# A change to a kernel

A Trainium2 kernel in raw Bass. Each change is traced through the code before it is run; then its result is given, and at the end why.

## The inputs

From the reference program:

~~~python
D_MODEL = 1024
BATCH = 1
SEQ = 1024
DEPTH = 1
CHUNK = 64
Q_BLOCK = 128
DIFF_HEADS = 4
DIFF_DH = 64
DIFF_QK_W = DIFF_HEADS * 2 * DIFF_DH
DIFF_V_W = DIFF_HEADS * 2 * DIFF_DH
GLA_HEADS = 4
GLA_DK = 64
GLA_DV = 128
GLA_QK_W = GLA_HEADS * GLA_DK
GLA_V_W = GLA_HEADS * GLA_DV
GLA_RANK = 16
GLA_GATE_NORM = 16.0
IN_WIDTHS = (DIFF_QK_W, DIFF_QK_W, DIFF_V_W,
             GLA_QK_W, GLA_QK_W, GLA_V_W, GLA_V_W, GLA_RANK,
             D_MODEL, D_MODEL)
IN_WIDTH = sum(IN_WIDTHS)
N_EXPERTS = 32
TOP_K = 4
D_FF = D_MODEL
SWIGLU_LIMIT = 7.0
SWIGLU_ALPHA = 1.702
MOE_BLOCK = 128
N_MOD = 6
EPS = 1e-6
kernel_name = 'hybrid_diffattn_gla_moe_block'
_drawn_inputs = setup_inputs
def setup_inputs(seed: int = 0) -> dict:
    key = jax.random.key(seed)
    ks = jax.random.split(key, 26)
    f32 = jnp.float32
    L, D, E, F = DEPTH, D_MODEL, N_EXPERTS, D_FF
    def nrm(k, shape, scale):
        return jax.random.normal(k, shape, f32) * scale
    return {
        'x': nrm(ks[0], (BATCH, SEQ, D), 1.0),
        'c': nrm(ks[1], (BATCH, D), 1.0),
        'w_ada': nrm(ks[2], (L, D, N_MOD * D), D ** -0.5),
        'b_ada': nrm(ks[3], (L, N_MOD * D), 0.02),
        'norm1_g': 1.0 + nrm(ks[4], (L, D), 0.1),
        'w_in': nrm(ks[5], (L, D, IN_WIDTH), D ** -0.5),
        'lambda_q1': nrm(ks[6], (L, DIFF_DH), 0.1),
        'lambda_k1': nrm(ks[7], (L, DIFF_DH), 0.1),
        'lambda_q2': nrm(ks[8], (L, DIFF_DH), 0.1),
        'lambda_k2': nrm(ks[9], (L, DIFF_DH), 0.1),
        'diff_norm_g': 1.0 + nrm(ks[10], (L, 2 * DIFF_DH), 0.1),
        'w_alpha_up': nrm(ks[11], (L, GLA_RANK, GLA_QK_W), GLA_RANK ** -0.5),
        'b_alpha': nrm(ks[12], (L, GLA_QK_W), 0.1),
        'gla_norm_g': 1.0 + nrm(ks[13], (L, GLA_DV), 0.1),
        'w_branch_diff': nrm(ks[14], (L, DIFF_V_W, D), DIFF_V_W ** -0.5),
        'w_branch_gla': nrm(ks[15], (L, GLA_V_W, D), GLA_V_W ** -0.5),
        'w_out': nrm(ks[16], (L, D, D), D ** -0.5),
        'norm2_g': 1.0 + nrm(ks[17], (L, D), 0.1),
        'w_router': nrm(ks[18], (L, D, E), D ** -0.5),
        'b_router': nrm(ks[19], (L, E), 0.01),
        'w_gate_up': nrm(ks[20], (L, E, D, 2 * F), D ** -0.5),
        'b_gate_up': nrm(ks[21], (L, E, 2 * F), 0.01),
        'w_down': nrm(ks[22], (L, E, F, D), F ** -0.5),
        'b_down': nrm(ks[23], (L, E, D), 0.01),
        'final_norm_g': 1.0 + nrm(ks[24], (D,), 0.1),
    }
def setup_inputs(seed=0):
    import zlib
    import numpy as np
    out = dict(_drawn_inputs(seed))
    spreads = {}
    factors = {'lambda_q1': 125.968,
     'lambda_k2': 142.472,
     'b_gate_up': 8.0,
     'b_down': 8.0,
     'lambda_k1': 5.047}
    for name, (base, spread) in spreads.items():
        noise = np.random.default_rng([zlib.crc32(name.encode()), seed]).standard_normal(out[name].shape)
        drawn = base * np.exp(spread * noise) if base else spread * noise
        out[name] = jnp.asarray(drawn.astype(out[name].dtype))
    for name, factor in factors.items():
        out[name] = (out[name] * factor).astype(out[name].dtype)
    return out
~~~

## The kernel

This version passes the check below. Parts that the changes do not touch are left out, as marked.

~~~python
import math
from contextlib import ExitStack
import concourse.bass as bass
from concourse import mybir
F32 = mybir.dt.float32
F32R = mybir.dt.float32r
I32 = mybir.dt.int32
U32 = mybir.dt.uint32
ALU = mybir.AluOpType
ACT = mybir.ActivationFunctionType
AX = mybir.AxisListType.X
P = 128
D = 1024
SEQ = 1024
KT = D // P
NT = SEQ // P
CHUNK = 64
HEADS = 4
DH = 64
DV = 128
RANK = 16
NE = 32
TOPK = 4
FF = 1024
# ... lines 25 to 29 left out
N = 512
SLOTS = 2
GROUP = SLOTS * P
SMALL_BLOCK = P // 2
MAX_ROUNDS = 62
LIST = SEQ
NO_ROW = 8191
LIST_WORDS = 3
CH = 4
FC = FF // CH
# ... lines 40 to 43 left out
def wait_apart(eng, sem, value):
    eng.wait_ge(sem, value)
    eng.sem_inc(PASSED[0], 1)
class Count:
    def __init__(self, eng, sem, base=0):
        self.eng, self.sem, self.base, self.n = eng, sem, base, 0
    def inc(self, ins):
        self.n += 1
        return ins.then_inc(self.sem, 1)
    def wait(self):
        self.eng.wait_ge(self.sem, self.base + self.n)
    def step(self, ins):
        self.inc(ins)
# ... lines 57 to 62 stand in the diff
    return pe.matmul(out, a[1], w[0], start=False, stop=last)
def phase_modulate(nc, m):
    sem, sb = m.sem, m.scoped
    HALF = KT // 2
    TURNED = 3
    RING = 6
    C_ROWS, VEC_ROWS = KT, 2 * KT
    SMALL = C_ROWS + VEC_ROWS + KT + 2
    G_COL = C_ROWS + VEC_ROWS
    with ExitStack() as ctx:
        small = sb(ctx, "small_rows", [SMALL, P], F32)
        cols = sb(ctx, "small_columns", [P, SMALL], F32)
# ... lines 75 to 79 left out
        sq = sb(ctx, "sq0", [P, D], F32)
        st = sb(ctx, "st0", [P, 3, NT], F32)
        vec = sb(ctx, "shift_scale", [P, 2, KT], F32)
        one = sb(ctx, "one_column", [P, 1], F32)
        pt = m.psum(ctx, "pt0", [P, TURNED, SEQ])
        pv = m.psum(ctx, "pv0", [P, 2, N])
        ps = pv[:, 1, P:P + SMALL]
# ... lines 87 to 95 left out
        summed = sem("m_summed")
# ... lines 97 to 109 left out
        block = ctx.enter_context(nc.Block())
# ... lines 111 to 120 left out
        def _(sp):
            for t in range(NT):
                sp.dma_start(xt[:, t], m.x[0, t * P:(t + 1) * P, :]).then_inc(x_in[t], 16)
            w = m.w_ada.rearrange("a r (v n) -> a r v n", n=D)
            for i in range(2 * KT):
                h, k = i // KT, i % KT
                if i >= RING:
                    last = i - RING
                    pe_uses, dve_uses = counts(last + 1)
                    if on_pe(last % KT):
                        sp.wait_ge(by_pe_used, pe_uses)
                    else:
                        sp.wait_ge(part_done, dve_uses)
                sp.dma_start(piece_of(i), w[0, k * P:(k + 1) * P, 0:2, h * N:(h + 1) * N]).then_inc(wada_in[i % RING], 16)
            load_w_in(m, sp, 0, ahead_in)
            sp.wait_ge(ahead_in, 16)
# ... lines 137 to 175 left out
        def _(pool):
            pool.memset(m.ident[:], 0.0).then_inc(const_done, 1)
            pool.wait_ge(const_done, 1)
            pool.affine_select(out=m.ident[:], in_=m.ident[:], compare_op=ALU.not_equal, fill=1.0, base=0,
                               pattern=[[-1, P]], channel_multiplier=1).then_inc(const_done, 1)
            pool.memset(m.eps[:], EPS).then_inc(const_done, 1)
            pool.memset(one[:], 1.0).then_inc(const_done, 1)
# ... lines 183 to 288 left out
    sem, sb = m.sem, m.scoped
# ... lines 290 to 297 left out
        ps = m.psum(ctx, "ps1", [P, 4, N])
# ... lines 299 to 314 left out
        block = ctx.enter_context(nc.Block())
# ... lines 316 to 323 left out
        def _(pool):
            for q in range(1, CHUNKS):
                if q >= 2:
                    pool.wait_ge(lo, (q - 1) * KT)
                load_w_in(m, pool, q, raw_in[q % 2])
# ... lines 329 to 444 left out
def phase_attention(nc, m):
    sem, sb = m.sem, m.scoped
    G = 4
# ... lines 448 to 454 left out
        bias = sb(ctx, "a_bias", [P, 2, SEQ], F32)
# ... lines 456 to 461 left out
        at = sb(ctx, "a_at", [P, SEQ], F32)
        aT = sb(ctx, "a_aT", [P, SEQ], F32)
        sq = sb(ctx, "a_sq", [P, DV], F32)
        kept = sb(ctx, "a_kept", [P, 2 * NT, DV], F32)
        nrm = sb(ctx, "a_nrm", [P, 3, 2 * NT], F32)
# ... lines 467 to 475 left out
        on = at[:].rearrange("p (b j n) -> p b j n", b=2, j=G)
# ... lines 477 to 480 left out
        once_in = sem("a_once_in")
# ... lines 482 to 488 left out
        biased = sem("a_biased")
# ... lines 490 to 497 left out
        sumsq = sem("a_sumsq")
        logd = sem("a_logd")
        rstd = sem("a_rstd")
        normed = sem("a_normed")
        turned_o = sem("a_turned_o")
        hi = sem("a_hi")
        lo = sem("a_lo")
# ... lines 505 to 513 left out
        block = ctx.enter_context(nc.Block())
# ... lines 515 to 843 left out
def phase_gla(nc, m):
    sem, sb = m.sem, m.scoped
    HALF = NT // 2
# ... lines 847 to 867 left out
        sq = sb(ctx, "g_sq", [P, 2, HEADS, DV], F32)
# ... lines 869 to 871 left out
        on = sb(ctx, "g_on", [P, 2, HEADS, DV], F32)
# ... lines 873 to 878 left out
        once_in = sem("g_once_in")
# ... lines 880 to 900 left out
        gated = sem("g_gated")
        summed = sem("g_summed")
        rooted = sem("g_rooted")
# ... lines 904 to 908 left out
        block = ctx.enter_context(nc.Block())
# ... lines 910 to 1009 left out
            def step(a, ab, t, tb, more):
                if t is not None:
                    within(t, tb)
                    between(t, tb, 0)
                if a is not None:
                    turn(a, ab)
                if t is not None:
                    between(t, tb, 1)
                if a is not None:
                    score(a, ab)
                if more:
                    sums(a + 1)
# ... lines 1022 to 1062 left out
            def step(a, ab, t, tb, more):
                if a is not None:
                    copy_turned(a, ab)
                if t is not None:
                    squares(t, tb)
                if more:
                    decay_exps(a + 1, 1 - ab, t is not None)
# ... lines 1070 to 1097 left out
            def scale(a, b):
                dve.wait_ge(tile_in[b], 8 * (a - b) + 16)
                dve.wait_ge(exp_done, a + 2)
                dve.scalar_tensor_tensor(out=qs[:, b, 0], in0=qk[:, b, 0], scalar=DH ** -0.5, in1=ex[:, 0], op0=ALU.mult, op1=ALU.mult).then_inc(scaled_done, 1)
                for j in range(2):
                    dve.tensor_tensor(qs[:, b, 1 + j], qk[:, b, 1], ex[:, 1 + j], ALU.mult).then_inc(scaled_done, 1)
# ... lines 1104 to 1112 left out
            def gate(t, b):
                dve.wait_ge(squared, t + 1)
                dve.wait_ge(v_in[b], 16 * (t - b) + 32)
                dve.tensor_tensor(kept[:, t].rearrange("p (b a) n -> p a b n", a=2), pO[:, :, 0:2],
                                  gr[:, b].rearrange("p (b a n) -> p a b n", b=2, a=2), ALU.mult).then_inc(gated, 1)
# ... lines 1118 to 1129 left out
            def step(a, ab, t, tb, more):
                if a is not None:
                    scale(a, ab)
                if t is not None:
                    update(t, tb, 0)
                    update(t, tb, 1)
                if a is not None:
                    mask(a, ab)
                if t is not None:
                    gate(t, tb)
                    sum_squares(t, tb)
# ... lines 1141 to 1154 left out
    sem, sb = m.sem, m.scoped
# ... lines 1156 to 1159 left out
        gate = sb(ctx, "gate_in", [P, 2, 2, SEQ], F32)
        tmp = sb(ctx, "merge_tmp", [P, 2, N], F32)
        mg = sb(ctx, "merge_out", [P, 2, N], F32)
        ps = m.psum(ctx, "ps3", [P, 2, 2, N])
# ... lines 1164 to 1169 left out
        summed = sem("b_summed")
# ... lines 1171 to 1174 left out
        block = ctx.enter_context(nc.Block())
# ... lines 1176 to 1210 left out
        def _(act):
            act.sem_inc(unit, 4)
            def weights(q, b):
                act.wait_ge(raw_in[b], 16 * (q - b) + 32)
                act.wait_ge(unit, 2 * q + 2)
                act.activation(wH[:, b].rearrange("p k n -> p (k n)"), raw[:, b].rearrange("p j k n -> p (j k n)"), ACT.Copy).then_inc(whi, 1)
            def rest(q, b):
                act.wait_ge(gate_in[b], 16 * (q - b) + 32)
                act.activation(gate[:, b], gate[:, b], ACT.Sigmoid).then_inc(gate_on, 1)
                for half in range(2):
                    u = 2 * q + half
                    act.wait_ge(summed, u + 1)
                    act.activation(m.mTH[:, bass.ds(q, 1), half * N:(half + 1) * N].rearrange("p a n -> p (a n)"), mg[:, half], ACT.Copy).then_inc(hi, 1)
            tiles_ahead(act, weights, rest)
# ... lines 1225 to 1245 left out
        def _(pe):
            pe.sem_inc(scaled, 4)
            def body(q, b):
                pe.wait_ge(wlo, q + 3)
                for half in range(2):
                    u = 2 * q + half
                    pe.wait_ge(scaled, 2 * u + 2)
                    cols = slice(half * N, (half + 1) * N)
                    for j, (oH, oL) in enumerate(((m.aTH, m.aTL), (m.gTH, m.gTL))):
                        for k in range(HEADS):
                            kk = j * HEADS + k
                            ins = three(pe, ps[:, half, j], (wH[:, b, kk], wL[:, b, kk]), (oH[:, k, cols], oL[:, k, cols]), k == 0, k == HEADS - 1)
                    ins.then_inc(unit, 1)
            tiles(pe, body)
def routing_tiles(m, ctx, name, rank_ps=None):
    r, sb, sem = Memory(), m.scoped, m.sem
# ... lines 1262 to 1266 left out
    r.hot = sb(ctx, name + "_hot", [P, 2, TOPK, NE], F32)
    r.mask = sb(ctx, name + "_mask", [P, 2, NE], F32)
    r.rank = sb(ctx, name + "_rank", [P, NE], F32)
    r.at = sb(ctx, name + "_at", [P, TOPK, NE], F32)
    r.slot = sb(ctx, name + "_slot", [P, 2, TOPK], F32)
    r.slotu = m.slotu
    r.wc = sb(ctx, name + "_wc", [P, 2, NE], F32)
    r.ps = m.psum(ctx, name + "_ps", [P, 4, P])
# ... lines 1275 to 1306 left out
        ins = dve.tensor_tensor(m.so_far[:, t], m.so_far[:, t - 1], r.mask[:, b], ALU.add)
    else:
        ins = dve.tensor_copy(m.so_far[:, t], r.mask[:, b])
# ... lines 1310 to 1323 left out
        ins = dve.scalar_tensor_tensor(out=r.wc[:, b], in0=r.hot[:, b, k], scalar=w[:, k:k + 1], in1=r.wc[:, b], op0=ALU.mult, op1=ALU.add)
# ... lines 1325 to 1337 left out
    v.step(dve.scalar_tensor_tensor(out=r.slot[:, b], in0=r.idf[:, b, 0:TOPK], scalar=float(LIST), in1=r.slot[:, b], op0=ALU.mult, op1=ALU.add))
# ... lines 1339 to 1367 left out
    sem, sb = m.sem, m.scoped
# ... lines 1369 to 1374 left out
        x2 = sb(ctx, "o_x2", [P, 2, D], F32)
        h2 = sb(ctx, "o_h2", [P, 2, D], F32)
        h2T = sb(ctx, "o_h2T", [P, D], F32)
        sq = sb(ctx, "o_sq", [P, D], F32)
        nrm = sb(ctx, "o_nrm", [P, NT, 4], F32)
        wr = sb(ctx, "o_wr", [P, KT, NE], F32)
        br = sb(ctx, "o_br", [P, NE], F32)
        ps = m.psum(ctx, "ps4", [P, 2, D])
# ... lines 1383 to 1395 left out
        once_in = sem("o_once_in")
# ... lines 1397 to 1402 left out
        added = sem("o_added")
        sumsq = sem("o_sumsq")
        rooted = sem("o_rooted")
        rstd = sem("o_rstd")
# ... lines 1407 to 1413 left out
        block = ctx.enter_context(nc.Block())
# ... lines 1415 to 1567 left out
    sem, sb = m.sem, m.scoped
# ... lines 1569 to 1602 left out
        block = ctx.enter_context(nc.Block())
        @block.sync
        def _(sp):
            for j in range(4):
                sp.dma_start(braw[j * NE:(j + 1) * NE], m.b_gate_up[0, :, (j // 2) * FF:(j // 2 + 1) * FF]).then_inc(bias_raw, 16)
            for c in range(2):
                for half in range(2):
                    load_gu(m, sp, 0, c, c, half, m.gu_in[c][half])
                load_dn(m, sp, 0, c, c, m.dn_in[c])
            sp.wait_ge(bias_up, 1)
            for j in range(2):
                sp.dma_start(m.hidden_bias[:, j * FF:(j + 1) * FF], braw[2 * j * NE:(2 * j + 1) * NE]).then_inc(bias_kept, 16)
            sp.wait_ge(bias_kept, 32)
# ... lines 1616 to 1637 left out
        def _(act):
            act.wait_ge(r.shifted, 1)
            act.activation(r.sh[:, LAST % 2], r.sh[:, LAST % 2], ACT.Exp).then_inc(r.exped, 1)
            act.wait_ge(bias_up, 1)
            act.activation(m.bias_hl[:], braw[:], ACT.Copy).then_inc(bias_hi, 1)
            for j in range(PIECES):
                act.wait_ge(m.gu_in[0][j // 2], 16)
                gu_high(act, m, 0, j)
        @block.tensor
        def _(pe):
            rank_tokens(pe, m, r, LAST, 0)
            pe.wait_ge(r.counted, 1)
            pe.matmul(pc[0:NE, 0:1], m.so_far[:, LAST], m.ones[:, 0:1], start=True, stop=True).then_inc(filled, 1)
            pe.wait_ge(cum_in, 1)
            pe.matmul(pw[0:NE, 0:2], m.below[0:NE, 0:NE], cnt[:, 2:4], start=True, stop=True)
            pe.matmul(pw[0:NE, 2:6], m.ones[0:NE, 0:NE], cnt[:, 2:6], start=True, stop=True).then_inc(cummed, 1)
            pe.wait_ge(rows_in, 1)
            for j in range(2):
                pe.matmul(ptab[0:1, j * ROWS:(j + 1) * ROWS], m.ones[0:NE, 0:1], rv[:, j], start=True, stop=True)
            pe.matmul(pe_of[:, 0:ROWS], m.ones[0:NE, :], rv[:, 0], start=True, stop=True).then_inc(rows_out, 1)
            turn_weights(pe, m, r, LAST, 0)
# ... lines 1659 to 1755 left out
def phase_experts(nc, m):
    sem, sb = m.sem, m.scoped
    KD = FC // P
    QG = 4
    with ExitStack() as ctx:
        gu_raw, dn_raw, bias, pick = m.gu_raw, m.dn_raw, m.gu_bias, m.pick
        gu_hi, gu_lo = m.gu_hi, m.gu_lo
        dn_hi = sb(ctx, "e_dn_hi", [P, 2, KD, D], F32R)
        dn_lo = sb(ctx, "e_dn_lo", [P, 2, KD, D], F32R)
        xg, rows = m.xg, m.rows
        xT = sb(ctx, "e_xT", [P, SLOTS, KT, P], F32)
# ... lines 1767 to 1770 left out
        a_hi = sb(ctx, "e_a_hi", [P, KD, P], F32R)
        a_lo = sb(ctx, "e_a_lo", [P, KD, P], F32R)
# ... lines 1773 to 1775 left out
        ys = sb(ctx, "e_y", [P, SLOTS, D], F32)
        warm = sb(ctx, "e_warm", [P, 1], F32)
        dest = sb(ctx, "e_dest", [P, 2, SLOTS, 2], I32)
        p_gu = m.psum(ctx, "e_pgu", [P, 2, 2, FC])
        p_dn = m.psum(ctx, "e_pdn", [P, SLOTS, D])
# ... lines 1781 to 1786 left out
        dn_lo_done = sem("e_dn_lo_done")
        hidden = sem("e_hidden")
        x_half_used = sem("e_x_half_used")
        with_bias = sem("e_with_bias")
# ... lines 1791 to 1797 left out
        a_lo_done = sem("e_a_lo_done")
# ... lines 1799 to 1805 left out
        dest_kept = sem("e_dest_kept")
        y_out = sem("e_y_out")
        low_out = sem("e_low_out")
        half_scattered = sem("e_half_scattered")
# ... lines 1810 to 1817 stand in the diff
        def expert_of(eng, r):
            return entry(eng, r, 0, NE - 1)
        def rounds(eng, body):
            def count(j, least, top):
                return eng.value_load(m.rounds[0:1, j:j + 1], min_val=least, max_val=top)
            n, later, both = count(0, 2, MAX_ROUNDS), count(1, 1, MAX_ROUNDS - 1), count(2, 1, MAX_ROUNDS)
# ... lines 1824 to 1842 left out
        def kept(eng, value):
            return value if isinstance(value, int) else eng.snap(value)
        @block.sync
        def _(sp):
            def gu(e, c, b, half):
                load_gu(m, sp, e, c, b, half, gu_in[b][half])
            def dn(e, c, b):
# ... lines 1850 to 1855 stand in the diff
                wait_apart(sp, gu_lo_done, (half + 1) * QG // 2)
                gu(0, 2, 0, half)
            def body(r, U, two, final=False):
                here = expert_of(sp, r)
# ... lines 1860 to 1865 stand in the diff
                    for half in range(2):
                        wait_apart(sp, gu_lo_done, QG * q4 + QG * (c + 1) + (half + 1) * QG // 2)
                        if c == 0 or not final:
                            gu(here if c == 0 else there, (c + 3) % CH, (c + 1) % 2, half)
                        else:
                            sp.sem_inc(gu_in[(c + 1) % 2][half], 16)
                    wait_apart(sp, dn_lo_done, KD * q4 + KD * (c + 1))
                    if c < 2 or not final:
# ... lines 1874 to 1879 stand in the diff
            n = sp.value_load(m.rounds[0:1, 0:1], min_val=1, max_val=MAX_ROUNDS)
            end = sp.value_load(m.rounds[0:1, 1:2], min_val=0, max_val=MAX_ROUNDS)
            with sp.Fori(0, end) as r:
                U = sp.snap(entry(sp, r, 3, 4 * (MAX_ROUNDS * SLOTS)))
                two = entry(sp, r, 2, 1)
                with sp.If(two > 0):
# ... lines 1886 to 1888 left out
            U = sp.snap(entry(sp, end, 3, 4 * (MAX_ROUNDS * SLOTS)))
            two = entry(sp, end, 2, 1)
            with sp.If(two > 0):
                body(end, U, True, True)
# ... lines 1893 to 1903 stand in the diff
            for b in range(2):
# ... lines 1905 to 1910 stand in the diff
                at = entry(pool, r, 1, NE * LIST - P)
                load_rows(m, pool, at)
            def gather(s):
                gather_rows(pool, m, s)
            def choose(r):
                for g in range(2):
                    rows_ = slice(g * 2 * NE, (g + 1) * 2 * NE)
                    pool.tensor_copy(pick[rows_, g], m.pick_of[rows_, bass.ds(r, 1)].to_broadcast([2 * NE, P])).then_inc(picked, 1)
            def add_rows(s, part, done):
                pool.indirect_dma_start(out=m.y_sum[:, :], out_offset=bass.IndirectOffsetOnAxis(ap=dest[0:part.stop - part.start, 0, s, 0:1].bitcast(U32), axis=0),
                                        in_=ys[part, s], in_offset=None, compute_op=ALU.add).then_inc(done, 16)
            def scatter(blocks, r):
                wait_apart(pool, y_out, blocks + 2)
                add_rows(0, slice(0, P), scattered)
                wait_apart(pool, scattered, 16 * r + 16)
            def scatter_halves(blocks, halves):
                wait_apart(pool, y_out, blocks + 2)
# ... lines 1928 to 1931 left out
                pool.sem_inc(pair_ready, 16)
            pool.sem_inc(pair_ready, 16)
# ... lines 1934 to 1938 left out
            pool.tensor_copy(dest[:, 1], rows[:, :, 1:3]).then_inc(dest_kept, 1)
            wait_apart(pool, dest_kept, 1)
            fetch(1)
            def body(r, U, two, first):
                B = kept(pool, U // 4)
# ... lines 1944 to 1950 left out
                pool.tensor_copy(dest[:, 0], dest[:, 1]).then_inc(dest_kept, 1)
# ... lines 1952 to 1954 left out
                wait_apart(pool, dest_kept, 2 * r + 2)
                pool.tensor_copy(dest[:, 1], rows[:, :, 1:3]).then_inc(dest_kept, 1)
                wait_apart(pool, dest_kept, 2 * r + 3)
                fetch(r + 2)
                wait_apart(pool, pick_used, r + 1)
                choose(r + 1)
                wait_apart(pool, picked, 2 * r + 4)
# ... lines 1962 to 1969 stand in the diff
            wait_apart(pool, rows_in, 32 * n + 64)
        @block.tensor
        def _(pe):
# ... lines 1973 to 1975 left out
            pe.sem_inc(y_out, 2)
            def turn_x(r, i):
# ... lines 1978 to 1981 left out
                for k in range(4):
                    kk = 4 * (i % 2) + k
                    ins = pe.transpose(p_xt[:, k * P:(k + 1) * P], xg[:, 1 - i // 2, kk * P:(kk + 1) * P], m.ident[:])
                ins.then_inc(x_turned, 1)
            def turn_a(n):
                pe.wait_ge(activated, n + 2)
                pe.wait_ge(a_lo_done, n + 1)
# ... lines 1989 to 1991 left out
            def both(out, a, w, first, last):
                pe.matmul(out, a, w[0], start=first, stop=False)
                return pe.matmul(out, a, w[1], start=False, stop=last)
            def down(n, q, blocks, c, s):
                pe.wait_ge(a_lo_done, n + 2)
                pe.wait_ge(dn_lo_done, KD * q + KD)
                if c == 0:
                    pe.wait_ge(y_out, blocks - s)
                for half in range(2):
                    cols = slice(half * N, (half + 1) * N)
                    for k in range(KD):
                        w = (dn_hi[:, c % 2, k, cols], dn_lo[:, c % 2, k, cols])
                        begin, end = c == 0 and k == 0, c == CH - 1 and k == KD - 1
                        if s:
                            ins = both(p_dn[:, s, cols], a_hi[:, k], w, begin, end)
                        else:
                            ins = three(pe, p_dn[:, s, cols], (a_hi[:, k], a_lo[:, k]), w, begin, end)
                ins.then_inc(dn_done, 1)
            for i in range(4):
# ... lines 2011 to 2013 left out
                for k in range(4):
                    kk = 4 * half + k
                    ins = pe.transpose(p_dn[:, s, kk * P:(kk + 1) * P], xg[:, s, kk * P:(kk + 1) * P], m.ident[:])
                ins.then_inc(x_turned, 1)
            def body(r, U, two, first):
                B = kept(pe, U // 4)
                q4 = kept(pe, 4 * r)
                ahead = two or first
                for l, c, s, last, (pc, ps) in units(two):
# ... lines 2023 to 2028 left out
                    for k in range(KT):
# ... lines 2030 to 2037 left out
                        if k == KT // 2 and by_pe(two, c, s):
                            if l == 0:
                                pe.wait_ge(picked, 2 * r + 2)
                            to = TOP if s else slice(0, P)
# ... lines 2042 to 2050 left out
                        if c == CH - 1 and last and k == KT // 2 - 1:
                            ins.then_inc(x_half_used, 1)
                    ins.then_inc(hidden, 1)
                    if l or not first:
                        down(n - 1, q4 + (pc if l else -1), B + 2, pc, ps)
                    if s == 0 and c in (1, 2):
# ... lines 2057 to 2063 stand in the diff
                b = c % 2
                if j % 2 == 0:
                    act.wait_ge(gu_in[b][j // 2], 32 * r + 16 * (c // 2) + 16)
                gu_high(act, m, b, j)
            def dn_piece(r, c, j):
# ... lines 2069 to 2071 left out
                act.activation(dn_hi[:, b, j], dn_raw[:, b, j], ACT.Copy).then_inc(dn_hi_done, 1)
            def stage_x(r, i):
                count = 4 * r + i
                act.wait_ge(x_turned, count + 1)
                act.activation(xT[:, 1 - i // 2, 4 * (i % 2):4 * (i % 2) + 4].rearrange("p k n -> p (k n)"), p_xt[:], ACT.Copy).then_inc(xT_done, 1)
            def spill(n, parity):
                act.wait_ge(hidden, n + 3)
                act.wait_ge(with_bias, n + 1)
                act.activation(low[:], p_gu[BOTTOM, parity], ACT.Copy).then_inc(low_out, 1)
            def swish(n, parity, on_pe, s=0):
                if s:
                    act.wait_ge(with_bias, n + 3)
                    act.activation(sg[TOP], gb[TOP, 0], ACT.Gelu_apprx_sigmoid).then_inc(swished, 1)
                elif on_pe:
                    act.wait_ge(hidden, n + 3)
                    act.wait_ge(activated, n + 1)
                    act.activation(sg[:], p_gu[:, parity, 0], ACT.Gelu_apprx_sigmoid).then_inc(swished, 1)
# ... lines 2089 to 2108 left out
            def evacuate(n, s, done, count, kept):
                act.wait_ge(dn_done, n + 3)
                if done is not None:
                    act.wait_ge(done, count)
                act.wait_ge(dest_kept, kept)
                act.activation(ys[:, s], p_dn[:, s], ACT.Copy, scale=dest[:, 0, s, 1:2].bitcast(F32)).then_inc(y_out, 1)
# ... lines 2115 to 2153 left out
            def body(r, U, two, first):
# ... lines 2155 to 2208 left out
                        stage_x(r + 1, 2 * c - 2)
                if two:
# ... lines 2211 to 2217 stand in the diff
                b = c % 2
                dve.wait_ge(gu_hi_done, count + 1)
                gu_low(dve, m, b, j)
            def dn_piece(count, c, j):
                b = c % 2
                dve.wait_ge(dn_hi_done, count + 1)
                dve.tensor_tensor(dn_lo[:, b, j], dn_raw[:, b, j], dn_hi[:, b, j].bitcast(F32), ALU.subtract).then_inc(dn_lo_done, 1)
            def with_biases(n, c, parity, r):
                dve.wait_ge(hidden, n + 3)
                dve.wait_ge(bias_in[c % 2], r * 32 + (16 * (c // 2) + 32) if c % 2 else r * 16 + 32)
                dve.tensor_tensor(gb[:], p_gu[:, parity], bias[:, c % 2], ALU.add).then_inc(with_bias, 1)
                dve.wait_ge(with_bias, n + 3)
                dve.tensor_scalar(gb[:, 1], gb[:, 1], 1.0 - LIMIT, 1.0 + LIMIT, ALU.max, ALU.min).then_inc(up_clamped, 1)
            def with_low(n, parity):
                dve.wait_ge(low_out, n + 1)
                dve.tensor_tensor(gb[TOP], p_gu[TOP, parity], low[:], ALU.add).then_inc(with_bias, 1)
                dve.wait_ge(with_bias, n + 3)
                dve.tensor_scalar(gb[TOP, 1], gb[TOP, 1], 1.0 - LIMIT, 1.0 + LIMIT, ALU.max, ALU.min).then_inc(up_clamped, 1)
            def activate(n, parity, on_pe, s=0):
# ... lines 2237 to 2241 left out
                if on_pe:
                    dve.tensor_scalar(gb[:, 1], p_gu[:, parity, 1], 1.0 - LIMIT, 1.0 + LIMIT, ALU.max, ALU.min).then_inc(up_clamped, 1)
# ... lines 2244 to 2285 left out
            def body(r, U, two, first):
                if not (two or first):
                    return single(r, U)
                for l, c, s, last, (pc, ps) in units(two):
# ... lines 2290 to 2315 left out
                    if (c, s) == (CH - 1, 0):
                        low_x(r + 1, 0)
                        if not by_pe(two, c, s):
                            with_biases(n, c, l % 2, r)
                        low_x(r + 1, 1)
                        activate(n, l % 2, by_pe(two, c, s))
                    while todo:
# ... lines 2323 to 2403 stand in the diff
    with ExitStack() as ctx:
        m = Memory()
        m.x, m.c_, m.w_ada, m.b_ada, m.norm1_g, m.w_in = x, c, w_ada, b_ada, norm1_g, w_in
# ... lines 2407 to 2410 left out
        m.w_down, m.b_down, m.final_g, m.out = w_down, b_down, final_norm_g, out
        def dram(name, shape, dt=F32):
# ... lines 2413 to 2417 left out
        m.x2 = dram("residual", [SEQ, D])
# ... lines 2419 to 2421 left out
        m.y_sum = dram("expert_sum", [SEQ + P, D])
        PASSED[:] = [nc.alloc_semaphore("passed")]
        phase_sems = []
        def sem(name):
            phase_sems.append(nc.alloc_semaphore(name))
            return phase_sems[-1]
        def end_phase():
            nc.clear_and_free_semaphores(phase_sems)
            phase_sems.clear()
            nc.all_engine_barrier()
        m.sem = sem
        m.scoped = lambda c, name, shape, dt: c.enter_context(nc.sbuf_tensor(name, shape, dt))
        m.psum = lambda c, name, shape: c.enter_context(nc.psum_tensor(name, shape, F32))
        sb = lambda name, shape, dt: m.scoped(ctx, name, shape, dt)
        m.gate2 = sb("gate2", [P, D], F32)
        m.ident = sb("ident", [P, P], F32)
        m.eps = sb("eps", [P, 1], F32)
        m.cols = sb("norm_cols", [P, 2], F32)
        m.csil = sb("silu_c", [P, KT], F32)
        m.wcT = sb("weights_transposed", [NE, NT, P], F32)
        m.table = sb("rounds", [1, MAX_ROUNDS + 2, 4], I32)
        m.rounds = sb("round_count", [1, 6], I32)
        vectors = ExitStack()
        m.mod = m.scoped(vectors, "mod", [P, 3 * D], F32)
        with ExitStack() as merged:
            with ExitStack() as scope:
                with ExitStack() as normed:
# ... lines 2449 to 2456 left out
                    scope.enter_context(nc.sbuf_tensor("right_pad", [P, 24], F32, side="right"))
                    m.aTH = scope.enter_context(nc.sbuf_tensor("aT_hi", [P, HEADS, SEQ], F32R, side="right"))
# ... lines 2459 to 2474 left out
            def right(name, shape, dt):
                return routing.enter_context(nc.sbuf_tensor(name, shape, dt, side="right"))
# ... lines 2477 to 2482 left out
            m.ones = right("ones", [P, P], F32)
            phase_out(nc, m)
# ... lines 2485 to 2499 stand in the diff
            m.dn_in = kept[4:6]
            m.gathered = kept[6:6 + SLOTS]
            m.rows_in, m.scattered, m.gu_hi_done, m.gu_lo_done = kept[8:12]
            phase_route(nc, m)
# ... lines 2504 to 2515 stand in the diff
def laid_out(name, a):
    if name == "w_gate_up":
        a = a.reshape(1, NE, 2, KT // 2, P, 2, CH, FC).transpose(0, 1, 6, 2, 4, 3, 5, 7)
    if name == "w_down":
        a = a.reshape(1, NE, CH, FC // P, P, D).transpose(0, 1, 2, 4, 3, 5)
# ... lines 2521 to 2536 left out
~~~

## The check

Each version is built for the chip and then run in the instruction-level simulator with its race detector on. The run must end, and the outputs must be finite and agree with the reference within bounds. A version can fail by a data race, a semaphore race, a deadlock, NaN or inf, wrong values, a read of memory that it has not written, or a refusal by the build. The simulator fills memory that was never written with NaN and refuses most reads of bytes that still belong to an earlier tile.

## Change 1, to the kernel above

~~~diff
--- before.py
+++ after.py
@@ -57,6 +57,8 @@
         self.wait()
 class Memory:
     pass
+def next_offset(nc):
+    return -(-nc.sbuf_base // 32) * 32
 def three(pe, out, a, w, first, last):
     pe.matmul(out, a[0], w[0], start=first, stop=False)
     pe.matmul(out, a[0], w[1], start=False, stop=False)
@@ -1810,8 +1812,8 @@
         pair_scattered = sem("e_pair_scattered")
         pair_ready = sem("e_pair_ready")
         TOP, BOTTOM = slice(0, SMALL_BLOCK), slice(SMALL_BLOCK, P)
-        once_in = sem("e_once_in")
         scattered = m.scattered
+        ct = combine_tiles(nc, m, ctx, p_gu, p_dn, xT, ys)
         block = ctx.enter_context(nc.Block())
         def entry(eng, r, j, top):
             return eng.value_load(m.table[0:1, bass.ds(r, 1), j:j + 1].rearrange("p a b -> p (a b)"), min_val=0, max_val=top)
@@ -1850,6 +1852,14 @@
                 load_dn(m, sp, e, c, b, dn_in[b])
             def bs(e, c, b):
                 load_bias(m, sp, e, c, b, bias_in[b])
+            both = sp.value_load(m.rounds[0:1, 2:3], min_val=1, max_val=MAX_ROUNDS)
+            pairs_from = sp.value_load(m.rounds[0:1, 5:6], min_val=0, max_val=16)
+            def first_sums(r):
+                wait_apart(sp, scattered, 16 * r + 16)
+                wait_apart(sp, pair_ready, 16 * both + pairs_from)
+                sp.dma_start(ct.bd, m.b_down[0]).then_inc(ct.bd_in, 16)
+                for t in range(4):
+                    sp.dma_start(ct.y[t], m.y_sum[t * P:(t + 1) * P, :]).then_inc(ct.y_in[t], 16)
             for b in range(2):
                 sp.sem_inc(bias_in[b], 16)
             for half in range(2):
@@ -1860,6 +1870,8 @@
                 there = None if final else expert_of(sp, r + 1)
                 q4 = sp.snap(4 * r)
                 for c in range(CH):
+                    if final and not two and c == CH - 1:
+                        first_sums(r)
                     if two and c < CH - 1:
                         wait_apart(sp, with_bias, U + 2 * c + 2)
                         bs(here, c + 1, (c + 1) % 2)
@@ -1874,6 +1886,8 @@
                         dn(here if c < 2 else there, (c + 2) % CH, c % 2)
                     else:
                         sp.sem_inc(dn_in[c % 2], 16)
+                if two and final:
+                    first_sums(r)
                 if not two:
                     sp.sem_inc(bias_in[0], 16)
                     sp.sem_inc(bias_in[1], 32)
@@ -1893,11 +1907,14 @@
             with sp.Else():
                 body(end, U, False, True)
             wait_apart(sp, gu_lo_done, 16 * n + 4)
-            sp.dma_start(m.c_bd, m.b_down[0]).then_inc(once_in, 16)
-            sp.dma_start(m.c_gf, m.final_g.rearrange("(a d) -> a d", a=1).to_broadcast([P, D])).then_inc(once_in, 16)
-            for t in range(2):
-                sp.dma_start(m.c_x2[:, t], m.x2[t * P:(t + 1) * P, :]).then_inc(once_in, 16)
-            wait_apart(sp, once_in, 64)
+            for t in range(4):
+                sp.dma_start(ct.x2[t], m.x2[t * P:(t + 1) * P, :]).then_inc(ct.x2_in[t], 16)
+            units_done = sp.value_load(m.rounds[0:1, 4:5], min_val=4, max_val=4 * MAX_ROUNDS)
+            wait_apart(sp, with_bias, 4 * end + units_done + 2)
+            sp.dma_start(ct.gf, m.final_g.rearrange("(a d) -> a d", a=1).to_broadcast([P, D])).then_inc(ct.gf_in, 16)
+            for t in range(4, NT):
+                sp.dma_start(ct.y[t], m.y_sum[t * P:(t + 1) * P, :]).then_inc(ct.y_in[t], 16)
+                sp.dma_start(ct.x2[t], m.x2[t * P:(t + 1) * P, :]).then_inc(ct.x2_in[t], 16)
             for half in range(2):
                 wait_apart(sp, gu_in[0][half], 32 * n + 32)
                 wait_apart(sp, gu_in[1][half], 32 * n + 16)
@@ -1905,6 +1922,7 @@
                 wait_apart(sp, dn_in[b], 32 * n + 16)
             wait_apart(sp, bias_in[0], 16 * n + 16)
             wait_apart(sp, bias_in[1], 32 * n + 16)
+            combine_sync(sp, m, ct)
         @block.gpsimd
         def _(pool):
             def fetch(r):
@@ -1962,8 +1980,8 @@
                 if two:
                     scatter_halves(B + 1, 16 if first else pool.snap(16 * r + halves_from))
             total, n = rounds(pool, body)
-            B = pool.snap(total // 4)
-            scatter(B, n)
+            before_last = pool.value_load(m.rounds[0:1, 1:2], min_val=1, max_val=MAX_ROUNDS - 1)
+            combine_pool(pool, m, ct, dest, dn_lo_done, 4 * KD * before_last)
             both = pool.value_load(m.rounds[0:1, 2:3], min_val=1, max_val=MAX_ROUNDS)
             wait_apart(pool, gathered[0], 16 * n + 16)
             wait_apart(pool, gathered[1], 16 * both + 16)
@@ -2057,7 +2075,16 @@
                         turn_x(r + 1, 2 * c - 2 if ahead else c + 1)
             total, n = rounds(pe, body)
             turn_a(total - 1)
-            down(total - 1, 4 * n - 1, 0, CH - 1, 0)
+            pe.wait_ge(a_lo_done, total + 1)
+            pe.wait_ge(dn_lo_done, KD * (4 * n - 1) + KD)
+            for half in range(2):
+                cols = slice(half * N, (half + 1) * N)
+                for kk in range(KD):
+                    w = (dn_hi[:, 1, kk, cols], dn_lo[:, 1, kk, cols])
+                    ins = three(pe, p_dn[:, 0, cols], (a_hi[:, kk], a_lo[:, kk]), w, False, kk == KD - 1)
+                ins.then_inc(ct.last_half, 1)
+            pe.wait_ge(y_out, total // 4 + 1)
+            combine_tensor(pe, m, ct)
         @block.scalar
         def _(act):
             def gu_piece(r, c, j):
@@ -2211,7 +2238,8 @@
                     evacuate(n - 1, 1, None if first else pair_ready, 0 if first else act.snap(16 * r + doubled_from), 2 * r + 2)
             total, n = rounds(act, body)
             high_a(total - 1)
-            evacuate(total - 1, 0, scattered, 16 * n, 2 * n)
+            act.activation(warm[:], m.eps[:], ACT.Sqrt)
+            combine_scalar(act, m, ct)
         @block.vector
         def _(dve):
             def gu_piece(count, c, j):
@@ -2323,81 +2351,161 @@
                         piece()
             total, n = rounds(dve, body)
             low_a(total - 1)
-def phase_combine(nc, m):
-    sem, sb = m.sem, m.scoped
-    with ExitStack() as ctx:
-        y = sb(ctx, "c_y", [P, 2, D], F32)
-        bd, gf, x2 = m.c_bd, m.c_gf, m.c_x2
-        acc = sb(ctx, "c_acc", [P, 2, D], F32)
-        res = sb(ctx, "c_res", [P, 2, D], F32)
-        sq = sb(ctx, "c_sq", [P, D], F32)
-        nrm = sb(ctx, "c_nrm", [P, NT, 4], F32)
-        ps = m.psum(ctx, "ps7", [P, 2, D])
-        y_in = [sem(f"c_y_in{i}") for i in range(2)]
-        biased = sem("c_biased")
-        summed = sem("c_summed")
-        gated = sem("c_gated")
-        x3 = sem("c_x3")
-        sumsq = sem("c_sumsq")
-        rooted = sem("c_rooted")
-        rstd = sem("c_rstd")
-        done = sem("c_done")
-        out_done = [sem(f"c_out{i}") for i in range(2)]
-        block = ctx.enter_context(nc.Block())
-        @block.sync
-        def _(sp):
-            for t in range(NT):
-                b = t % 2
-                if t >= 2:
-                    sp.wait_ge(x3, t - 1)
-                sp.dma_start(y[:, b], m.y_sum[t * P:(t + 1) * P, :]).then_inc(y_in[b], 16)
-                if t >= 2:
-                    sp.dma_start(x2[:, b], m.x2[t * P:(t + 1) * P, :]).then_inc(y_in[b], 16)
-        @block.tensor
-        def _(pe):
-            for t in range(NT):
-                if t >= 2:
-                    pe.wait_ge(summed, t - 1)
-                for half in range(2):
-                    cols = slice(half * N, (half + 1) * N)
-                    ins = pe.matmul(ps[:, t % 2, cols], m.wcT[:, t], bd[:, cols], start=True, stop=True)
-                ins.then_inc(biased, 1)
-        @block.vector
-        def _(dve):
-            def scale(t):
-                b = t % 2
-                dve.wait_ge(rooted, t + 1)
-                dve.reciprocal(nrm[:, t, 2:3], nrm[:, t, 1:2]).then_inc(rstd, 1)
-                dve.wait_ge(rstd, t + 1)
-                if t >= 2:
-                    dve.wait_ge(out_done[b], 16 * (t // 2))
-                dve.scalar_tensor_tensor(out=res[:, b], in0=acc[:, b], scalar=nrm[:, t, 2:3], in1=gf, op0=ALU.mult, op1=ALU.mult).then_inc(done, 1)
-            for t in range(NT):
-                b = t % 2
-                dve.wait_ge(y_in[b], 32 * (t // 2) + 16)
-                dve.wait_ge(biased, t + 1)
-                if t >= 2:
-                    dve.wait_ge(done, t - 1)
-                dve.tensor_tensor(acc[:, b], y[:, b], ps[:, b], ALU.add).then_inc(summed, 1)
-                dve.wait_ge(summed, t + 1)
-                dve.tensor_tensor(acc[:, b], acc[:, b], m.gate2[:], ALU.mult).then_inc(gated, 1)
-                dve.wait_ge(gated, t + 1)
-                dve.tensor_tensor(acc[:, b], acc[:, b], x2[:, b], ALU.add).then_inc(x3, 1)
-                if t:
-                    scale(t - 1)
-            scale(NT - 1)
-        @block.scalar
-        def _(act):
-            for t in range(NT):
-                b = t % 2
-                act.wait_ge(x3, t + 1)
-                act.activation(sq[:], acc[:, b], ACT.Square, accum_out=nrm[:, t, 0:1]).then_inc(sumsq, 1)
-                act.wait_ge(sumsq, t + 1)
-                act.activation(nrm[:, t, 1:2], nrm[:, t, 0:1], ACT.Sqrt, scale=1.0 / D, bias=m.eps[:, 0:1]).then_inc(rooted, 1)
-                act.wait_ge(done, t + 1)
-                act.dma_start(m.out[0, t * P:(t + 1) * P, :], res[:, b]).then_inc(out_done[b], 16)
-            for b in range(2):
-                act.wait_ge(out_done[b], 16 * (NT // 2))
+            dve.wait_ge(scattered, 16 * n)
+            dve.wait_ge(dest_kept, 2 * n)
+            combine_vector(dve, m, ct, dest[:, 0, 0, 1:2].bitcast(F32))
+def combine_tiles(nc, m, ctx, p_gu, p_dn, junk, ys):
+    k, sem = Memory(), m.sem
+    HALF_GU, HALF_DN = KT * 2 * FC * 4, FC // P * D * 4
+    gu0, gu1 = m.raw_at, m.raw_at + HALF_GU
+    dn0, dn1 = m.raw_at + 2 * HALF_GU, m.raw_at + 2 * HALF_GU + HALF_DN
+    def over(name, shape, dt, at):
+        return nc.alloc_sbuf_tensor_at(name, shape, dt, offset=at)
+    y_early = over("c_y_early", [P, 4, D], F32, gu1)
+    y_late = over("c_y_late", [P, 4, D], F32, m.gu_hi_at)
+    x2_early = over("c_x2_early", [P, 4, D], F32, gu0)
+    x2_late = over("c_x2_late", [P, 4, D], F32, m.gu_lo_at)
+    k.y = [y_early[:, t] for t in range(4)] + [y_late[:, t] for t in range(4)]
+    k.x2 = [x2_early[:, t] for t in range(4)] + [x2_late[:, t] for t in range(4)]
+    k.bd = over("c_bias_rows", [NE, D], F32, dn0)[:]
+    k.gf = over("c_final_g", [P, D], F32, m.gu_bias_at)[:]
+    k.wc3 = over("c_weight_parts", [3 * NE, NT, P], F32R, dn0 + 4 * D)
+    k.bd3 = over("c_bias_parts", [3 * NE, D], F32R, dn1)
+    k.hot = over("c_token_rows", [P, NT, P], F32R, dn1 + 4 * D)
+    k.y_hi = over("c_y_hi", [P, D], F32R, m.gu_hi_at + HALF_GU)
+    k.y_lo = over("c_y_lo", [P, D], F32R, m.gu_hi_at + HALF_GU + 4 * D)
+    k.placei = m.scoped(ctx, "c_place", [P, P], I32)
+    k.place = k.placei[:].bitcast(F32)
+    k.to = m.scoped(ctx, "c_to", [P, 1], F32)
+    k.nrm = m.scoped(ctx, "c_nrm", [P, NT, 4], F32)
+    k.last = ys[:, 0]
+    k.junk = junk[:, 0].rearrange("p k n -> p (k n)")
+    k.ps = [p_gu[:].rearrange("p b g n -> p (b g n)"), p_dn[:, 1], p_dn[:, 0]]
+    k.y_in = [sem(f"c_y_in{i}") for i in range(NT)]
+    k.x2_in = [sem(f"c_x2_in{i}") for i in range(NT)]
+    k.bd_in = sem("c_bd_in")
+    k.gf_in = sem("c_gf_in")
+    k.pooled = sem("c_pooled")
+    k.hot_done = sem("c_hot_done")
+    k.bd_done = sem("c_bd_done")
+    k.last_half = sem("c_last_half")
+    k.last_gated = sem("c_last_gated")
+    k.last_hi = sem("c_last_hi")
+    k.last_lo = sem("c_last_lo")
+    k.gated = sem("c_gated")
+    k.added = sem("c_added")
+    k.x3 = sem("c_x3")
+    k.sumsq = sem("c_sumsq")
+    k.rooted = sem("c_rooted")
+    k.rstd = sem("c_rstd")
+    k.done = sem("c_done")
+    k.out_done = sem("c_out_done")
+    return k
+def combine_sync(sp, m, k):
+    for t in range(NT):
+        sp.wait_ge(k.done, t + 1)
+        sp.dma_start(m.out[0, t * P:(t + 1) * P, :], k.y[t]).then_inc(k.out_done, 16)
+    sp.wait_ge(k.out_done, 16 * NT)
+def combine_pool(pool, m, k, dest, dn_lo_done, dn_before):
+    c = Count(pool, k.pooled)
+    wc = m.wcT[:].rearrange("p t n -> p (t n)")
+    parts = [k.wc3[j * NE:(j + 1) * NE].rearrange("p t n -> p (t n)") for j in range(3)]
+    c.inc(pool.iota(k.placei[:], [[1, P]], base=0, channel_multiplier=0))
+    c.inc(pool.tensor_copy(k.to[:], dest[:, 0, 0, 0:1]))
+    wait_apart(pool, dn_lo_done, dn_before + 3 * FC // P)
+    c.inc(pool.tensor_copy(parts[0], wc))
+    c.inc(pool.tensor_copy(parts[2], wc))
+    c.wait()
+    c.inc(pool.tensor_copy(k.place, k.placei[:]))
+    c.step(pool.tensor_tensor(parts[1], wc, parts[0].bitcast(F32), ALU.subtract))
+    wait_apart(pool, k.bd_in, 16)
+    c.step(pool.tensor_tensor(k.bd, k.bd, m.gate2[0:NE], ALU.mult))
+    wait_apart(pool, dn_lo_done, dn_before + 4 * FC // P)
+    c.inc(pool.tensor_copy(k.bd3[0:NE], k.bd))
+    c.step(pool.tensor_copy(k.bd3[NE:2 * NE], k.bd))
+    pool.tensor_tensor(k.bd3[2 * NE:3 * NE], k.bd, k.bd3[0:NE].bitcast(F32), ALU.subtract).then_inc(k.bd_done, 1)
+    for t in range(NT):
+        pool.tensor_scalar(k.hot[:, t], k.place, float(t * P), k.to[:, 0:1], ALU.add, ALU.is_equal).then_inc(k.hot_done, 1)
+def combine_tensor(pe, m, k):
+    def residual(t):
+        pe.wait_ge(k.x2_in[t], 16)
+        if t == 2:
+            pe.wait_ge(k.last_gated, 2)
+        if t >= 3:
+            pe.wait_ge(k.x3, t - 2)
+        for half in range(2):
+            cols = slice(half * N, (half + 1) * N)
+            pe.matmul(k.ps[t % 3][:, cols], m.ident[:], k.x2[t][:, cols], start=True, stop=False)
+    def bias(t):
+        pe.wait_ge(k.bd_done, 1)
+        for half in range(2):
+            cols = slice(half * N, (half + 1) * N)
+            pe.matmul(k.ps[t % 3][:, cols], k.wc3[:, t], k.bd3[:, cols], start=False, stop=False)
+    def last_block(t):
+        pe.wait_ge(k.hot_done, t + 1)
+        for half in range(2):
+            cols = slice(half * N, (half + 1) * N)
+            pe.wait_ge(k.last_hi, half + 1)
+            pe.matmul(k.ps[t % 3][:, cols], k.hot[:, t], k.y_hi[:, cols], start=False, stop=False)
+            pe.wait_ge(k.last_lo, half + 1)
+            ins = pe.matmul(k.ps[t % 3][:, cols], k.hot[:, t], k.y_lo[:, cols], start=False, stop=True)
+        ins.then_inc(k.added, 1)
+    for t in range(2):
+        residual(t)
+        bias(t)
+    for t in range(2):
+        last_block(t)
+    for t in range(2, NT):
+        residual(t)
+        bias(t)
+        last_block(t)
+def combine_scalar(act, m, k):
+    for half in range(2):
+        cols = slice(half * N, (half + 1) * N)
+        act.wait_ge(k.last_gated, half + 1)
+        act.activation(k.y_hi[:, cols], k.last[:, cols], ACT.Copy).then_inc(k.last_hi, 1)
+    for t in range(NT):
+        act.wait_ge(k.x3, t + 1)
+        act.activation(k.junk, k.y[t], ACT.Square, accum_out=k.nrm[:, t, 0:1]).then_inc(k.sumsq, 1)
+        act.wait_ge(k.sumsq, t + 1)
+        act.activation(k.nrm[:, t, 1:2], k.nrm[:, t, 0:1], ACT.Sqrt, scale=1.0 / D, bias=m.eps[:, 0:1]).then_inc(k.rooted, 1)
+def combine_vector(dve, m, k, weight):
+    def gate(t):
+        dve.wait_ge(k.y_in[t], 16)
+        dve.tensor_tensor(k.y[t], k.y[t], m.gate2[:], ALU.mult).then_inc(k.gated, 1)
+    def last_gate(half):
+        cols = slice(half * N, (half + 1) * N)
+        dve.wait_ge(k.last_half, half + 1)
+        dve.scalar_tensor_tensor(out=k.last[:, cols], in0=k.ps[2][:, cols], scalar=weight, in1=m.gate2[:, cols], op0=ALU.mult, op1=ALU.mult).then_inc(k.last_gated, 1)
+    def last_low(half):
+        cols = slice(half * N, (half + 1) * N)
+        dve.wait_ge(k.last_hi, half + 1)
+        dve.tensor_tensor(k.y_lo[:, cols], k.last[:, cols], k.y_hi[:, cols].bitcast(F32), ALU.subtract).then_inc(k.last_lo, 1)
+    def add(t):
+        dve.wait_ge(k.gated, t + 1)
+        dve.wait_ge(k.added, t + 1)
+        dve.tensor_tensor(k.y[t], k.y[t], k.ps[t % 3], ALU.add).then_inc(k.x3, 1)
+    def scale(t):
+        dve.wait_ge(k.rooted, t + 1)
+        dve.reciprocal(k.nrm[:, t, 2:3], k.nrm[:, t, 1:2]).then_inc(k.rstd, 1)
+        dve.wait_ge(k.rstd, t + 1)
+        if t == 0:
+            dve.wait_ge(k.gf_in, 16)
+        dve.scalar_tensor_tensor(out=k.y[t], in0=k.y[t], scalar=k.nrm[:, t, 2:3], in1=k.gf, op0=ALU.mult, op1=ALU.mult).then_inc(k.done, 1)
+    gate(0)
+    last_gate(0)
+    gate(1)
+    last_gate(1)
+    last_low(0)
+    last_low(1)
+    gate(2)
+    for t in range(NT):
+        add(t)
+        if t + 3 < NT:
+            gate(t + 3)
+        if t:
+            scale(t - 1)
+    scale(NT - 1)
 def build(nc, x, c, w_ada, b_ada, norm1_g, w_in, lambda_q1, lambda_k1, lambda_q2, lambda_k2, diff_norm_g, w_alpha_up, b_alpha,
           gla_norm_g, w_branch_diff, w_branch_gla, w_out, norm2_g, w_router, b_router, w_gate_up, b_gate_up, w_down, b_down,
           final_norm_g, out):
@@ -2485,15 +2593,19 @@
             end_phase()
         vectors.close()
         with ExitStack() as raw:
+            m.raw_at = next_offset(nc)
             m.gu_raw = m.scoped(raw, "gu_raw", [P, 2, KT, 2, FC], F32)
             m.dn_raw = m.scoped(raw, "dn_raw", [P, 2, FC // P, D], F32)
+            m.gu_bias_at = next_offset(nc)
             m.gu_bias = m.scoped(raw, "gu_bias", [P, 2, 2, FC], F32)
             m.bias_hl = m.scoped(raw, "bias_hi_lo", [P, FF], F32R)
             m.pick_of = m.scoped(raw, "round_expert", [P, 64], F32)
             m.pick = m.scoped(raw, "picked_rows", [P, 2, P], F32R)
             m.xg = m.scoped(raw, "e_xg", [P, SLOTS, D], F32)
             m.rows = m.scoped(raw, "e_rows", [P, SLOTS, LIST_WORDS], I32)
+            m.gu_hi_at = next_offset(nc)
             m.gu_hi = m.scoped(raw, "e_gu_hi", [P, 2, KT, 2 * FC], F32R)
+            m.gu_lo_at = next_offset(nc)
             m.gu_lo = m.scoped(raw, "e_gu_lo", [P, 2, KT, 2 * FC], F32R)
             kept = [nc.alloc_semaphore(f"e_kept{i}") for i in range(12)]
             m.gu_in = [kept[0:2], kept[2:4]]
@@ -2504,12 +2616,7 @@
             end_phase()
             phase_sems.extend(kept)
             routing.close()
-            flat = m.gu_raw[:].rearrange("p b k g n -> p (b k g n)")
-            m.c_bd, m.c_gf = flat[0:NE, 0:D], flat[:, D:2 * D]
-            m.c_x2 = flat[:, 2 * D:4 * D].rearrange("p (t n) -> p t n", t=2)
             phase_experts(nc, m)
-            end_phase()
-            phase_combine(nc, m)
 _INS = ["x", "c", "w_ada", "b_ada", "norm1_g", "w_in", "lambda_q1", "lambda_k1", "lambda_q2", "lambda_k2", "diff_norm_g",
         "w_alpha_up", "b_alpha", "gla_norm_g", "w_branch_diff", "w_branch_gla", "w_out", "norm2_g", "w_router", "b_router",
         "w_gate_up", "b_gate_up", "w_down", "b_down", "final_norm_g"]
~~~

### Trace

1. Hunks in order.
- `next_offset`: rounds `nc.sbuf_base` up to 32 bytes.
- `once_in` goes; `ct = combine_tiles(...)` comes before the block.
- Sync: `first_sums(r)` loads `ct.bd` and `ct.y[0..3]` after `scattered` and `pair_ready`; called at `c == CH - 1` of a final single round, or after a final double round.
- Sync tail: `x2[0..3]`, a wait on `with_bias`, then `gf`, `y[4..7]`, `x2[4..7]`, then `combine_sync`.
- Pool: the last `scatter` goes; `combine_pool` comes.
- PE: the last `down` is unrolled with `last_half`, then `wait_ge(y_out, total // 4 + 1)`, `combine_tensor`.
- Scalar: the last `evacuate` goes; Sqrt into `warm`, `combine_scalar`.
- Vector: waits on `scattered`, `dest_kept`, then `combine_vector`.
- `phase_combine` is replaced by tensors placed over `gu_raw`, `dn_raw`, `gu_bias`, `gu_hi`, `gu_lo`; PSUM `p_gu`, `p_dn` reused.
- `build`: offsets recorded; `end_phase` and `phase_combine` removed.

2. Layout in bytes per partition. `HALF_GU` = 8·2·256·4 = 16384, `HALF_DN` = 2·1024·4 = 8192. `y_early` covers `gu_raw[:,1]`, `x2_early` covers `gu_raw[:,0]`, `y_late` covers `gu_hi[:,0]`, `x2_late` covers `gu_lo[:,0]`, 16384 each. `bd` and `wc3` (4096 each) fill `dn_raw[:,0]`; `bd3` and `hot` fill `dn_raw[:,1]`. `gf` fills `gu_bias` (2·2·256·4 = 4096). `y_hi`, `y_lo` take the first 8192 of `gu_hi[:,1]`. No two new tensors overlap. New SBUF is about 650 bytes. Semaphores rise by 30 less 1, and earlier phases free theirs.

3. `first_sums`, single final round r. Is `gu_raw[:,1]` free for `y[0..3]`? At c=2 sync loads chunk (2+3)%4 = 1 only if not final; chunk 3 of this round was loaded into buffer 1 at c=0. At c=2 the wait is `gu_lo_done >= 16r + 12 + 4`. The prologue waits for 2 and 4 before reloading buffer 0, so chunk 0 of round 0 holds counts 1..4 and chunk j of round r ends at 16r + 4(j+1). Count 16r+16 is chunk 3, the last reader of buffer 1. `bd` over `dn_raw[:,0]`: the c=2 wait `dn_lo_done >= 8r + 6` is chunk 2, the last real load into buffer 0. Both overlays follow their readers.

4. `y_sum` reads. `scatter(blocks, r)` in round r sends the previous round's block and waits `16r+16`; the removed `scatter(B, n)` sent the last block, now added by matmul. `scattered >= 16r+16` with r = end therefore covers every remaining full scatter. The value `pairs_from` sits in lines left out. `y[4..7]` are issued later on the same sequencer, after these waits.

5. Sync tail. `gu_lo_done >= 16n+4` is the pre-existing wait that covered writes into `gu_raw` and includes the trailing chunk; `x2_early` follows it. `y_late` and `x2_late` overwrite `gu_hi[:,0]`, `gu_lo[:,0]`, which PE reads for chunk 2 of the last round and, if the trailing piece is real, Scalar and Vector write before 16n+4. The wait `with_bias >= 4*end + units_done + 2`: `with_biases` waits `hidden >= n+3` and its increment is awaited as `n+3`, so the last unit total−1 gives total+2. That fits if `4*end + units_done` equals `total`; the meaning of `rounds[4]` is set in lines left out. If so, all gate-up matmuls and the last `bias` read precede `gf` and the late loads.

6. Pool instructions. `iota` and the `to` copy write fresh tiles; `dest[:, 0]` was written by Pool and waited on through `dest_kept`. `dn_before + 3*FC//P` = 8·before_last + 6 precedes `wc3`; `+ 4*FC//P` = +8 precedes `bd3` and `hot`. `(3*256)//128` = 6, matching step 3. `place` converts in place after `c.wait()`, and the following `c.step` waits for it before `hot` reads it.

7. Partition starts. `parts[1]` sits at partitions 32..63, `wc` and `parts[0]` at 0..31. `pool.tensor_tensor(parts[1], wc, parts[0]...)` has both inputs at 0; `bd3[64:96]` takes `bd` and `bd3[0:32]`, both at 0. The Trainium skill, VectorE: DVE Perf Modes, says the back end compares the start partitions of the SBUF inputs of `tensor_tensor`; these agree. The output shifts by 32 or 64 partitions on Pool. The Trainium skill, GPSIMD Engine Reference, gives each core its own 16 partitions for elementwise work and does not say whether a shifted output is refused. This stays a build risk, as does `tensor_scalar` with an immediate and a pointer scalar using `is_equal` on Pool. No Pool operand is in PSUM.

8. Algebra. `wc3` = [hi, lo, hi], `bd3` = [hi, hi, lo] over 96 partitions gives hi·hi + lo·hi + hi·lo. The old result was (y + wc·bd)·gate2 + x2. New: y·gate2 + (x2 + wc·(bd·gate2) + hot·last), with `last` = p_dn·weight·gate2. `hot[:, t][p, j]` = (j + 128t == to[p]), as lhsT it sends block row p to token row j. Padding rows aimed at index 1024 or above match nothing, provided `last` is finite, since 0·NaN poisons; padded rows come from gathered data times a weight in `dest`.

9. PSUM. `ps[0]` = `p_gu` (2 banks), `ps[1]` = `p_dn[:,1]`, `ps[2]` = `p_dn[:,0]`. `residual(0)` writes `p_gu` after PE has waited `a_lo_done >= total+1`, downstream of the last activation, so readers of `p_gu` are done. `residual(1)` follows `y_out >= total//4 + 1`; with the seed of 2 and the last evacuate removed, B blocks give 2 + (B−1) = B+1: every evacuation, including slot 1. `residual(2)` waits `last_gated >= 2`. For t=3, `x3 >= 1` frees `ps[0]`; t=7 waits `x3 >= 5`, the add of t=4, same `ps[1]`. `last_gate(0)` reads bank 0 of `p_dn[:,0]` while PE writes half 1 in the next bank: distinct banks. Each half has its own bank and `start=True` first.

10. `k.last` = `ys[:,0]`: Vector waits `scattered >= 16n`, the value the removed `evacuate` used, and `dest_kept >= 2n`, likewise carried over. `y_hi` over `gu_hi[:,1]` follows `last_half`, raised by a PE matmul after all gate-up matmuls; matmuls complete in order. `junk` = `xT[:,0]` is written after `x3`, downstream of PE `added`; consecutive Squares are separated by the `sumsq` wait. Trailing `low_x` reads on Vector precede `x3` in its queue, separated by waited instructions.

11. Cycle check. Vector: gate 0, last_gate 0, gate 1, last_gate 1, lows, gate 2, add 0. PE needs `x2_in[0]`, issued after `gu_lo_done >= 16n+4`, reached inside the rounds, and `bd_done`, from `first_sums`. `gated` counts in t order, so `t+1` is right. `gate(4)` needs the late loads, which also need `with_bias`. Scalar waits `x3`, Vector `scale(t−1)` waits `rooted >= t`: no cycle. Each load has its own semaphore; `out_done` is awaited only at 128.

12. Weighing. No fault follows from the printed lines. The riskiest access is the overwrite of `gu_hi[:,0]`, `gu_lo[:,0]` and `gu_bias`, closed by `wait_apart(sp, with_bias, 4 * end + units_done + 2)` if that sum is the unit total. Next come the Pool operand legality of step 7. The version is expected to pass.

Verdict before the run: it passes the check (chance of passing: 50 in 100).

### Result

The version failed with a data race.

~~~text
RaceCondition: Serialization hazard (Pool instruction with Q7 core 4 writing SBUF partitions 64-79 then Pool instruction with Q7 core 0 writing SBUF partitions 64-79): the earlier instruction is Pool instruction #517 and engine Pool is only synchronized with Pool instructions through #515 when the current instruction issues; two Q7 cores both reading, or both writing, the same 16 SBUF partitions at the same time can corrupt data and hang the Pool engine (seen on trn2 hardware). Make the Pool engine wait for the earlier instruction's completion before it issues the current one.
Earlier instruction:
I-9433 :  PL TensorCopy out=[dt.float32@c_to_set:[[1, 128], [1, 1]]] in=[dt.int32@e_dest_set:[[8, 128], [1, 1]]]  update:S[c_pooled]++1
Current instruction:
I-9441 :  PL TensorCopy out=[dt.float32r@c_weight_parts_8206_set+65536:[[1024, 32], [1, 1024]]] in=[dt.float32@weights_transposed_set:[[1024, 32], [1, 1024]]]  update:S[c_pooled]++1
~~~

## Trying a fix

The earlier instruction is #517, `pool.tensor_copy(k.to[:], dest[:, 0, 0, 0:1])`, on 128 partitions, so core 4 writes 64-79. The current one, I-9441, is `pool.tensor_copy(parts[2], wc)`. Its output offset 65536 over rows of 1024 starts at partition 64, and cores count from the operand's start, so core 0 writes 64-79. `combine_pool` first calls `c.wait()` after both; the wait on `dn_lo_done` covers no Pool completion. The slip recurs twice: the full `k.place` copy (core 2 on 32-47) before `parts[1]` (core 0 there), and `bd3[2 * NE:3 * NE]` (core 0 on 64-79) before the first `k.hot` (core 4). A repair can supply a Pool completion wait at each switch. Waiting on the `k.to` copy's count also covers the iota; the two `bd3` copies before them write disjoint partitions and need none.

~~~diff
--- before.py
+++ after.py
@@ -2412,10 +2412,10 @@
     parts = [k.wc3[j * NE:(j + 1) * NE].rearrange("p t n -> p (t n)") for j in range(3)]
     c.inc(pool.iota(k.placei[:], [[1, P]], base=0, channel_multiplier=0))
-    c.inc(pool.tensor_copy(k.to[:], dest[:, 0, 0, 0:1]))
+    c.step(pool.tensor_copy(k.to[:], dest[:, 0, 0, 0:1]))
     wait_apart(pool, dn_lo_done, dn_before + 3 * FC // P)
     c.inc(pool.tensor_copy(parts[0], wc))
     c.inc(pool.tensor_copy(parts[2], wc))
     c.wait()
-    c.inc(pool.tensor_copy(k.place, k.placei[:]))
+    c.step(pool.tensor_copy(k.place, k.placei[:]))
     c.step(pool.tensor_tensor(parts[1], wc, parts[0].bitcast(F32), ALU.subtract))
     wait_apart(pool, k.bd_in, 16)
@@ -2425,4 +2425,5 @@
     c.step(pool.tensor_copy(k.bd3[NE:2 * NE], k.bd))
     pool.tensor_tensor(k.bd3[2 * NE:3 * NE], k.bd, k.bd3[0:NE].bitcast(F32), ALU.subtract).then_inc(k.bd_done, 1)
+    pool.wait_ge(k.bd_done, 1)
     for t in range(NT):
         pool.tensor_scalar(k.hot[:, t], k.place, float(t * P), k.to[:, 0:1], ALU.add, ALU.is_equal).then_inc(k.hot_done, 1)
~~~

Each shifted output now starts only after the full-width Pool write before it has completed, and `hot` only after the shifted `bd3` write. The added waits count Pool instructions already issued, so they cannot deadlock; `bd_done` still reaches 1 for PE as before. The remaining risk is a second fault hidden behind this stop: the left-out meaning of `rounds[4]` and `rounds[5]`, or a late load racing with a last reader. The three Pool switches themselves look closed. Chance of passing: 76 in 100.

The patched version passed the check.

The run confirms that ordering these Pool instructions clears the race; the patched version was not run on a chip. The patch cures the fault. The three waits ran together, so the need for the second and third rests on the code. The first also holds back `parts[0]`, which did not need it: a wait just before `parts[2]` would have kept that overlap. The rest of the change stands.

## Why change 1 failed

The message gives the rule: two Q7 cores must not both write, or both read, the same 16 partitions at once, even in different tensors. The Trainium skill, GPSIMD Engine Reference, adds that consecutive Pool instructions are no barrier between cores. Before the change, `phase_combine` used no Pool. In the printed round body, `choose`, whose second copy starts at partition 64, has a wait on `dest_kept` before it and a wait on `picked` after it. On trn2 such a meeting has corrupted data and hung the engine; it depends on timing.

The trace in hindsight. Step 7 saw the place, "The output shifts by 32 or 64 partitions on Pool", and filed it as "a build risk". It never asked which core writes the shifted partitions or what may still be in flight there. Its reading that each core has its own fixed 16 partitions is false: the cores are counted from the operand's start partition. Step 6 cleared `iota` and the `to` copy because they "write fresh tiles". That assumed that Pool instructions on disjoint bytes need no order.

The printed `Count` shows that `inc` has no wait. The GPSIMD page cited in step 7 warns that cores run ahead of each other, which called for listing the waits around every shifted instruction.

Step 2 miscounted: `combine_tiles` adds 8 + 8 + 17 = 33 semaphores, not 30, with no bearing on the result. Step 12's "No fault follows from the printed lines" was false.

To carry over. When a change adds a Pool compute instruction, count the cores of each operand from that operand's start partition. An input and an output that start on the same partition do not make it safe, and the same cores on the same partitions do not make this hazard. A wait on another engine's semaphore does not by itself give that order.
